# A change to a kernel

A Trainium2 kernel in Tile for eight cores. Each change is traced through the code before it is run; then its result is given, and at the end why.

## The inputs

From the reference program:

~~~python
D_MODEL = 1024
BATCH = 1
SEQ = 1024
DEPTH = 1
GRID_W = 64
CTX_LEN = 256
N_MIXERS = 2
N_A_LAYERS = (DEPTH + N_MIXERS - 1) // N_MIXERS
N_B_LAYERS = DEPTH // N_MIXERS
POOL_WINDOWS = (2, 4, 8, 16)
POOL_GROUPS = 4
POOL_GROUP_DIM = D_MODEL // POOL_GROUPS
NA_HEADS = 16
NA_HEAD_DIM = D_MODEL // NA_HEADS
WIN_H = 8
WIN_W = 16
COL_BAND = 2 * WIN_W
D_FF = 2816
CONV_W = 3
ADA_CHUNKS = 6
EPS = 1e-6
NEG_INF = -1e30
kernel_name = 'hybrid_pool_natten_dit_block'
_drawn_inputs = setup_float32
def setup_float32(seed: int = 0) -> dict:
    key = jax.random.key(0)
    ks = jax.random.split(key, 19)
    D = D_MODEL
    G = POOL_GROUP_DIM
    def nrm(k, shape, s):
        return jax.random.normal(k, shape, jnp.float32) * s
    return {
        'x': nrm(ks[0], (BATCH, SEQ, D), 1.0),
        'c': nrm(ks[1], (BATCH, D), 1.0),
        'ctx': nrm(ks[2], (BATCH, CTX_LEN, D), 1.0),
        'c_ctx': nrm(ks[3], (D,), 1.0),
        'ada_w': nrm(ks[4], (DEPTH, D, ADA_CHUNKS * D), 0.5 * D ** -0.5),
        'ada_b': nrm(ks[5], (DEPTH, ADA_CHUNKS * D), 0.02),
        'mix_pre_g': 1.0 + nrm(ks[6], (DEPTH, D), 0.05),
        'mix_post_g': 1.0 + nrm(ks[7], (DEPTH, D), 0.05),
        'ffn_pre_g': 1.0 + nrm(ks[8], (DEPTH, D), 0.05),
        'ffn_post_g': 1.0 + nrm(ks[9], (DEPTH, D), 0.05),
        'pool_w': nrm(ks[10], (N_A_LAYERS, POOL_GROUPS, G, G), G ** -0.5),
        'pool_scale': 1.0 + nrm(ks[11], (N_A_LAYERS, D), 0.1),
        'na_w_qkv': nrm(ks[12], (N_B_LAYERS, D, 3 * D), D ** -0.5),
        'na_w_o': nrm(ks[13], (N_B_LAYERS, D, D), D ** -0.5),
        'na_rpb': nrm(ks[14], (N_B_LAYERS, NA_HEADS, 2 * WIN_H - 1, 2 * WIN_W - 1), 0.5),
        'ffn_w_up': nrm(ks[15], (DEPTH, D, 2 * D_FF), D ** -0.5),
        'ffn_conv_w': nrm(ks[16], (DEPTH, CONV_W, 2 * D_FF), CONV_W ** -0.5),
        'ffn_conv_b': nrm(ks[17], (DEPTH, 2 * D_FF), 0.02),
        'ffn_w_down': nrm(ks[18], (DEPTH, D_FF, D), D_FF ** -0.5),
    }
def setup_float32(seed=0):
    import zlib
    import numpy as np
    out = dict(_drawn_inputs(seed))
    spreads = {}
    factors = {'mix_pre_g': 3.61,
     'mix_post_g': 3.759,
     'ffn_pre_g': 3.001,
     'ffn_post_g': 3.77,
     'ffn_conv_b': 7.456}
    for name, (base, spread) in spreads.items():
        noise = np.random.default_rng([zlib.crc32(name.encode()), seed]).standard_normal(out[name].shape)
        drawn = base * np.exp(spread * noise) if base else spread * noise
        out[name] = __import__('jax').numpy.asarray(drawn.astype(out[name].dtype))
    for name, factor in factors.items():
        out[name] = (out[name] * factor).astype(out[name].dtype)
    return out
def setup_inputs():
    return {k: jnp.asarray(v).astype(jnp.bfloat16) for k, v in setup_float32(0).items()}
~~~

## The kernel

This version passes the check below. Lines that stand in the diff are not repeated here, as marked.

~~~python
import contextlib
import numpy as np
import ml_dtypes
import concourse.bass as bass
from concourse import mybir
BF = mybir.dt.bfloat16
F32 = mybir.dt.float32
ACTF = mybir.ActivationFunctionType
ALU = mybir.AluOpType
AX = mybir.AxisListType
EIGHT = ("core_a", "core_b", "hbm")
EPS = 1e-6
N = 1024
D = 1024
WINS = (2, 4, 8, 16)
FF = 2816
FS = FF // 4
FT = tuple((128 * f, 128 if f < 5 else 64) for f in range(6))
UC = ((0, 256), (256, 256), (512, 192))
CB = 2 * 320
CC = 128 + 32 + 128 + 128
def input_shard_spec():
    return {
        "c": (None, EIGHT),
        "ada_w": (None, EIGHT, None),
        "ffn_w_down": (None, ("core_b", "hbm"), None),
    }
def _table():
    out = np.zeros((8, 80, CB), np.float32)
    for r in range(8):
        for s in range(2):
            lo = 512 * s + 64 * r - 8
            start = min(max(lo, 0), N - 80)
            for q in range(64):
                t = 512 * s + 64 * r + q
                for g, w in enumerate(WINS):
                    a, b = max(t - w // 2, 0), min(t + w // 2, N)
                    out[r, a - start:b - start, 320 * s + 64 * g + q] += 1.0 / (b - a)
                    out[r, t - start, 320 * s + 64 * g + q] -= 1.0
                out[r, t - start, 320 * s + 256 + q] = 1.0
    return out.astype(ml_dtypes.bfloat16)
def _consts():
    out = np.zeros((128, CC), np.float32)
    out[:, 0:128] = np.eye(128)
    for p in range(128):
        out[p, 128 + 16 * (p // 64) + p % 16] = 1.0
        for m in range(128):
            out[p, 160 + m] = float(p % 32 == m % 32)
        out[p, 288 + 32 * (p % 4) + 16 * (p // 64) + p % 64 // 4] = 1.0
    return out.astype(ml_dtypes.bfloat16)
def _masks():
    out = np.zeros((8, 128, 2, 8), np.float32)
    for r in range(8):
        if r >= 4:
            out[r, :, 0, r - 4] = 1.0
        else:
            out[r, :, 1, r + 4] = 1.0
    return out
def kernel(tc, ins, outs):
    nc = tc.nc
    groups = [list(range(8))]
    pid = nc.partition_id()
    table_d = nc.inline_tensor(_table(), name="table_c")
    const_d = nc.inline_tensor(_consts(), name="const_c")
    mask_d = nc.inline_tensor(_masks(), name="mask_c")
    x_d = ins["x"][0]
    ET = mybir.EngineType
    with tc.sbuf_pool(name="sb", bufs=1) as sb, tc.sbuf_pool(name="wk", bufs=2) as wk, \
            tc.psum_pool(name="ps", bufs=8) as ps:
        def bank(nm, dt=F32, cols=512):
            return ps.tile([128, cols], dt, name=nm, tag="ps")
        mod1 = sb.tile([128, 16], F32, name="mod1")
        mod1r = sb.tile([128, 8, 16], F32, name="mod1r")
        mod2 = sb.tile([128, 24], F32, name="mod2")
        mod2r = sb.tile([128, 8, 24], F32, name="mod2r")
        u2T = [sb.tile([128, 8, 4, 64], BF, name=f"u2T{k}") for k in range(2)]
        u2a = [sb.tile([128, 8, 4, 64], BF, name=f"u2a{k}") for k in range(2)]
        edge = sb.tile([128, 4, 12], F32, name="edge")
        edger = sb.tile([128, 8, 4, 12], F32, name="edger")
        part = [sb.tile([128, D], BF, name=f"part{i}") for i in range(4)]
        recv = [sb.tile([128, D], BF, name=f"recv{i}") for i in range(4)]
        fin = [sb.tile([128, 256], BF, name=f"fin{i}") for i in range(4)]
        ga = [sb.tile([128, 8, 256], BF, name=f"ga{i}") for i in range(4)]
        q = nc.sync
        SYNC = mybir.DependencyInfo(mybir.DependencyClass.Sync, mybir.DependencyReason.DATA)
        ordered = contextlib.ExitStack()
        ordered.enter_context(tc.manual_schedule(engines={ET.PE, ET.Activation, ET.DVE, ET.Pool, ET.SP}))
        ccol = sb.tile([128, 1], BF, name="ccol")
        with nc.allow_non_contiguous_dma(reason="one short column"):
            q.dma_start(out=ccol[:], in_=ins["c"][0].rearrange("(p o) -> p o", o=1))
        adw = sb.tile([128, 2, D], BF, name="adw")
        q.dma_start(out=adw[:], in_=ins["ada_w"][0][:, 1024:3072].rearrange("p (c n) -> p c n", c=2))
        xs = [sb.tile([80, D], BF, name=f"xs{s}") for s in range(2)]
        st0 = 8 * ((63 * pid) // 8)
        st1 = 8 * ((63 * pid + 6) // 8) + 504
        q.dma_start(out=xs[0][:], in_=x_d[bass.ds(st0, 80), :])
        q.dma_start(out=xs[1][:], in_=x_d[bass.ds(st1, 80), :])
        bnd = sb.tile([80, CB], BF, name="bnd")
        q.dma_start(out=bnd[:], in_=table_d[bass.ds(pid, 1), :, :].rearrange("o p n -> (o p) n"))
        psr = sb.tile([1, D], BF, name="psr")
        q.dma_start(out=psr[:], in_=ins["pool_scale"][0:1, :])
        cst = sb.tile([128, CC], BF, name="cst")
# ... lines 103 to 114 stand in the diff
                sem = sems.pop(0)
                inc = cc.remote_dma_broadcast_einops(dst, src, remote_sem=sem, **kw)
                cc.wait_inc(sem, inc, acquire=[dst])
            def gate(dmas, after, why):
                for d in dmas:
                    tc.add_manual_dep(d.ins, after.ins.name, SYNC, reason=why)
            negh = sb.tile([128, 2], F32, name="negh")
            nc.gpsimd.memset(negh[:], -0.5)
# ... lines 123 to 133 stand in the diff
            nc.scalar.activation(warm[:], ones[:, 0:1], ACTF.Gelu_apprx_tanh)
            nc.scalar.activation(th[:], ccol[:], ACTF.Tanh, scale=0.5)
            sg = sb.tile([128, 1], F32, name="sg")
            nc.vector.tensor_scalar(out=sg[:], in0=th[:], scalar1=0.5, scalar2=0.5, op0=ALU.mult, op1=ALU.add)
            sc = sb.tile([128, 1], BF, name="sc")
            nc.vector.tensor_tensor(out=sc[:], in0=sg[:], in1=ccol[:], op=ALU.mult)
            m1p = bank("m1p")
            for j in range(16):
                nc.tensor.matmul(m1p[:, j:j + 1], adw[:, j // 8, 128 * (j % 8):128 * (j % 8) + 128], sc[:], start=True, stop=True)
            m1c = nc.vector.tensor_copy(out=mod1[:], in_=m1p[:, 0:16])
            bcast(mod1r[:], mod1[:], repeat="R p f -> S p R f")
            adw2 = sb.tile([128, 3, D], BF, name="adw2")
            wup = [sb.tile([128, 8, 2, w], BF, name=f"wup{i}") for i, (o, w) in enumerate(UC)]
            share = pid % 4
            def load_up(i):
                o, w = UC[i]
                return [q.dma_start(out=wup[i][:, :, h, :], in_=ins["ffn_w_up"][0].rearrange("(k p) n -> p k n", p=128)
                                    [:, :, bass.ds(share * FS + (FF * h + o), w)]) for h in range(2)]
            d = [q.dma_start(out=adw2[:], in_=ins["ada_w"][0][:, 3072:6144].rearrange("p (c n) -> p c n", c=3))]
            gate(d + load_up(0), m1c, "behind the first exchange")
            xss = sb.tile([80, 2], F32, name="xss")
            junk = [sb.tile([128, D], BF, name=f"junk{i}") for i in range(2)]
# ... lines 156 to 164 stand in the diff
                pp = bank("pp")
                nc.tensor.matmul(pp[:], ones[0:1, 0:128], psr[:, 512 * h:512 * h + 512], start=True, stop=True)
                nc.scalar.copy(psb[:, 512 * h:512 * h + 512], pp[:])
            for h in range(2):
                xp = bank("xp")
                for s in range(2):
                    nc.tensor.matmul(xp[64 * s:64 * s + 64, :], bnd[:, 320 * s + 256:320 * s + 320], xs[s][:, 512 * h:512 * h + 512],
                                     start=True, stop=True)
                nc.scalar.copy(xres[:, 512 * h:512 * h + 512], xp[:])
            vps = bank("vps", BF, 80)
            nc.tensor.transpose(vps[:], V[:], ident[0:80, 0:80])
            vc = sb.tile([128, 80], F32, name="vc")
            nc.vector.tensor_copy(out=vc[:], in_=vps[:])
            bndr = sb.tile([80, 2, 4, 64], BF, name="bndr")
            for s in range(2):
                nc.vector.tensor_scalar(out=bndr[:, s].rearrange("p g t -> p (g t)"), in0=bnd[:, 320 * s:320 * s + 256],
                                        scalar1=xr[:80, s:s + 1], scalar2=None, op0=ALU.mult)
            zps = [bank(f"zps{h}") for h in range(2)]
            for k in (4, 5, 6, 7, 0, 1, 2, 3):
                for s in range(2):
                    c0 = 128 * (k % 4) + 64 * s
                    nc.tensor.matmul(zps[k // 4][:, c0:c0 + 64], xs[s][:, 128 * k:128 * k + 128], bndr[:, s, k // 2, :],
                                     start=True, stop=True)
            m1 = sb.tile([128, 16], F32, name="m1")
            nc.vector.tensor_reduce(out=m1[:], in_=mod1r[:].rearrange("p r f -> p f r"), axis=AX.X, op=ALU.add)
            nc.vector.tensor_tensor(out=m1[:], in0=m1[:], in1=vc[:, 40:56], op=ALU.add)
            s1 = sb.tile([128, 8], F32, name="s1")
# ... lines 192 to 213 stand in the diff
                    c0 = 256 * (g % 2)
# ... lines 215 to 255 stand in the diff
            s2 = sb.tile([128, 8], F32, name="s2")
            nc.vector.scalar_tensor_tensor(out=s2[:], in0=m2[:, 8:16], scalar=1.0, in1=vc[:, 16:24], op0=ALU.add, op1=ALU.mult)
            G2 = sb.tile([128, 8], F32, name="G2")
            nc.vector.tensor_tensor(out=G2[:], in0=m2[:, 16:24], in1=vc[:, 24:32], op=ALU.mult)
# ... lines 260 to 267 stand in the diff
                nc.tensor.matmul(tps[e][:, c0:c0 + 128], yG[:, 128 * k:128 * k + 128], dr[:, 1, :], start=False, stop=True)
            lastev = None
            for kh in range(2):
                for k in range(4 * kh, 4 * kh + 4):
# ... lines 272 to 278 stand in the diff
                bcast(u2a[kh][:], u2T[kh][:], rearrange="R p S k t -> S p R k t")
            cw = sb.tile([4, 2, FS], BF, name="cw")
            msk = sb.tile([128, 2, 8], F32, name="msk")
            wdn = sb.tile([128, 6, D], BF, name="wdn")
            d = [q.dma_start(out=cw[0:3], in_=ins["ffn_conv_w"][0].rearrange("j (h n) -> j h n", h=2)[:, :, bass.ds(share * FS, FS)]),
                 q.dma_start(out=cw[3:4], in_=ins["ffn_conv_b"].rearrange("j (h n) -> j h n", h=2)[:, :, bass.ds(share * FS, FS)])]
            gate(d, m2c, "behind the second exchange")
# ... lines 286 to 298 stand in the diff
                for pr in range(2):
                    n = 2 * hp + pr
                    for j in range(2):
                        for qq in range(4):
                            nc.tensor.matmul(xp[32 * qq:32 * qq + 32, 256 * pr:256 * pr + 256],
                                             (selr[:, 32 * n:32 * n + 32] if j else cst[:, 288 + 32 * n:320 + 32 * n]),
                                             (yG if j else xres)[:, 256 * qq:256 * qq + 256], start=(j == 0), stop=(j == 1),
# ... lines 306 to 314 stand in the diff
            nc.vector.tensor_copy(out=qs[:], in_=cst[:, 160:288])
            cps = bank("cps", BF, 48)
            for h in range(2):
                for f, (o, sz) in enumerate(FT):
# ... lines 319 to 327 stand in the diff
                               bass.AP(u.tensor, u.offset, [list(u.ap[0]), [510, 2], [1, 2]]))
            def taps(u, a, w, dst):
                n = u.shape[0]
                nc.scalar.activation(a, u, ACTF.Identity, scale=w[:, 1:2], bias=w[:, 3:4])
                nc.vector.scalar_tensor_tensor(out=a[:, 1:512], in0=u[:, 0:511], scalar=w[:, 0:1], in1=a[:, 1:512], op0=ALU.mult, op1=ALU.add)
            def right(u, a, w, dst):
                nc.vector.scalar_tensor_tensor(out=dst, in0=u[:, 1:512], scalar=w[:, 2:3], in1=a[:, 0:511], op0=ALU.mult, op1=ALU.add)
            def up_unit(f):
                o, sz = FT[f]
                o -= UC[f // 2][0]
                W = wup[f // 2]
                b = wk.tile([128, 512], BF, name="b")
                g = wk.tile([128, 512], BF, name="g")
                if f < 5:
                    up = [bank(f"up{h}") for h in range(2)]
                    order = [(h, k) for h in range(2) for k in range(8)]
                    if f == 0:
                        order = [(h, k) for kh in range(2) for h in range(2) for k in range(4 * kh, 4 * kh + 4)]
                    for h, k in order:
                        nc.tensor.matmul(up[h][:], W[:, k, h, o:o + 128], u2a[k // 4][:, :, k % 4, :], start=(k == 0), stop=(k == 7))
                    a = [wk.tile([128, 512], F32, name=f"a{h}") for h in range(2)]
                    for h in range(2):
                        w = cwc[:, 6 * h + f, :]
                        taps(up[h][:], a[h][:], w, None)
                        pick(up[h][:], 6 * h + f, 128)
                        right(up[h][:], a[h][:], w, (b if h else a[0])[:, 0:511])
                    nc.scalar.activation(g[:, 0:511], a[0][:, 0:511], ACTF.Gelu_apprx_tanh)
                else:
                    up = bank("up5")
                    for k in range(8):
                        for h in range(2):
                            nc.tensor.matmul(up[64 * h:64 * h + 64, :], W[:, k, h, o:o + 64], u2a[k // 4][:, :, k % 4, :],
                                             start=(k == 0), stop=(k == 7), tile_position=(0, 64 * h))
                    a = wk.tile([128, 512], F32, name="a0")
                    pick(up[0:64], 5, 64)
                    pick(up[64:128], 11, 64)
                    taps(up[:], a[:], cwc[:, 5, :], None)
                    right(up[0:64], a[0:64], cwc[0:64, 5, :], a[0:64, 0:511])
# ... lines 366 to 414 stand in the diff
                                     recv[n][:, 256 * qq:256 * qq + 256], start=True, stop=True, tile_position=(0, 32 * qq))
                ss = sb.tile([128, 1], F32, name=f"fss{n}")
# ... lines 417 to 449 stand in the diff
~~~

## The check

Each version is built for the chip and then run in the instruction-level simulator with its race detector on. The run must end, and the outputs must be finite and agree with the reference within bounds. A version can fail by a data race, a semaphore race, a deadlock, NaN or inf, wrong values, a read of memory that it has not written, or a refusal by the build. The simulator fills memory that was never written with NaN and refuses most reads of bytes that still belong to an earlier tile. Tile gives a tile its slot at its first write; tiles of one tag take their slots in the order in which the code first writes them, while other ready work may be reordered; a deadlock over slots is found when the kernel is built.

## Change 1, to the kernel above

~~~diff
--- before.py
+++ after.py
@@ -103,12 +103,12 @@
         q.dma_start(out=cst[:], in_=const_d[:, :])
         ident = cst[:, 0:128]
         V = sb.tile([80, 128], BF, name="V")
-        q.dma_start(out=V[32:80, :], in_=ins["ada_b"][0].rearrange("(k p) -> k p", p=128))
+        nc.gpsimd.dma_start(out=V[32:80, :], in_=ins["ada_b"][0].rearrange("(k p) -> k p", p=128))
         for i, nm in enumerate(("mix_pre_g", "mix_post_g", "ffn_pre_g", "ffn_post_g")):
-            q.dma_start(out=V[8 * i:8 * i + 8, :], in_=ins[nm][0].rearrange("(k p) -> k p", p=128))
+            nc.gpsimd.dma_start(out=V[8 * i:8 * i + 8, :], in_=ins[nm][0].rearrange("(k p) -> k p", p=128))
         pw = sb.tile([128, 4, 2, 256], BF, name="pw")
         q.dma_start(out=pw[:], in_=ins["pool_w"][0].rearrange("g (k p) n -> p g k n", p=128))
-        with tc.collective(replica_groups=groups, sems=14,
+        with tc.collective(replica_groups=groups, sems=15,
                            shared_outs=[t[:] for t in [mod1r, mod2r, edger] + u2a + recv + ga]) as cc:
             sems = list(cc.sems)
             def bcast(dst, src, **kw):
@@ -123,11 +123,15 @@
             ones = sb.tile([128, 512], BF, name="ones")
             nc.vector.memset(ones[:], 1.0)
             nc.gpsimd.memset(edge[:], 0.0)
-            cwc = sb.tile([128, 12, 4], F32, name="cwc")
+            cwc = sb.tile([128, 12, 5], F32, name="cwc")
             nc.gpsimd.memset(cwc[:], 0.0)
             def power(e, p, n, nm):
                 r = sb.tile([128, n], F32, name=nm)
                 nc.gpsimd.tensor_tensor(out=r[:p], in0=e, in1=negh[:p, 0:n], op=ALU.pow)
+                return r
+            def power2(e, op, scalar, p, n, nm):
+                r = sb.tile([128, n], F32, name=nm)
+                nc.gpsimd.tensor_scalar(out=r[:p], in0=e, scalar1=scalar, scalar2=-0.5, op0=op, op1=ALU.pow)
                 return r
             th = sb.tile([128, 1], F32, name="th")
             warm = sb.tile([128, 1], F32, name="warm")
@@ -156,9 +160,7 @@
             nc.scalar.activation(junk[0][:80], xs[0][:], ACTF.Square, scale=1.0 / 32, accum_out=xss[:, 0:1])
             nc.vector.scalar_tensor_tensor(out=junk[1][:80], in0=xs[1][:], scalar=1.0 / 1024, in1=xs[1][:],
                                            op0=ALU.mult, op1=ALU.mult, accum_out=xss[:, 1:2])
-            xe = sb.tile([80, 2], F32, name="xe")
-            nc.gpsimd.tensor_scalar(out=xe[:], in0=xss[:], scalar1=EPS, scalar2=1.0, op0=ALU.add, op1=ALU.mult)
-            xr = power(xe[:], 80, 2, "xr")
+            xr = power2(xss[:], ALU.add, EPS, 80, 2, "xr")
             psb = sb.tile([128, D], BF, name="psb")
             xres = sb.tile([128, D], BF, name="xres")
             for h in range(2):
@@ -192,22 +194,20 @@
             nc.vector.scalar_tensor_tensor(out=s1[:], in0=m1[:, 0:8], scalar=1.0, in1=vc[:, 0:8], op0=ALU.add, op1=ALU.mult)
             G1 = sb.tile([128, 8], F32, name="G1")
             nc.vector.tensor_tensor(out=G1[:], in0=m1[:, 8:16], in1=vc[:, 8:16], op=ALU.mult)
-            dg1 = sb.tile([128, 8, 128], BF, name="dg1")
-            for k in range(8):
-                nc.gpsimd.tensor_scalar(out=dg1[:, k, :], in0=ident, scalar1=G1[:, k:k + 1], scalar2=1.0, op0=ALU.mult, op1=ALU.mult)
+            G1c = sb.tile([128, 8], BF, name="G1c")
+            nc.vector.tensor_copy(out=G1c[:], in_=G1[:])
             pw2 = sb.tile([128, 4, 2, 256], BF, name="pw2")
             pv = psb[:].rearrange("p (g o n) -> p g o n", g=4, o=1)
-            def scale_pool(g):
-                nc.vector.tensor_tensor(out=pw2[:, g], in0=pw[:, g], in1=pv[:, g].broadcast_to([128, 2, 256]), op=ALU.mult)
+            for g, e in ((0, nc.gpsimd), (2, nc.vector), (1, nc.gpsimd), (3, nc.vector)):
+                e.tensor_tensor(out=pw2[:, g], in0=pw[:, g], in1=pv[:, g].broadcast_to([128, 2, 256]), op=ALU.mult)
             zb = sb.tile([128, 8, 128], BF, name="zb")
             for k in range(4, 8):
                 nc.scalar.activation(zb[:, k, :], zps[1][:, 128 * (k - 4):128 * (k - 4) + 128], ACTF.Copy, scale=s1[:, k:k + 1])
-            scale_pool(2)
-            scale_pool(3)
             nc.vector.tensor_tensor(out=zb[:, 0:4, :], in0=zps[0][:].rearrange("p (k t) -> p k t", k=4),
                                     in1=s1[:, 0:4].unsqueeze(2).broadcast_to([128, 4, 128]), op=ALU.mult)
-            scale_pool(0)
-            scale_pool(1)
+            sums = sb.tile([128, 4], F32, name="sums")
+            nc.vector.scalar_tensor_tensor(out=junk[1][:], in0=xres[:], scalar=1.0 / 1024, in1=xres[:], op0=ALU.mult, op1=ALU.mult,
+                                           accum_out=sums[:, 0:1])
             yps = [bank(f"yps{h}") for h in range(2)]
             def ymm(g):
                 for k in range(2):
@@ -215,41 +215,42 @@
                     nc.tensor.matmul(yps[g // 2][:, c0:c0 + 256], zb[:, 2 * g + k, :], pw2[:, g, k, :], start=(k == 0), stop=(k == 1))
             G1b = sb.tile([128, D], F32, name="G1b")
             yG = sb.tile([128, D], BF, name="yG")
-            yss = sb.tile([128, 2], F32, name="yss")
-            sums = sb.tile([128, 4], F32, name="sums")
+            yss = sb.tile([128, 3], F32, name="yss")
             gp = [bank(f"gp{h}") for h in range(2)]
+            for h in (1, 0):
+                for k in range(4):
+                    nc.tensor.matmul(gp[h][:, 128 * k:128 * k + 128], G1c[:, 4 * h + k:4 * h + k + 1].broadcast_to([128, 128]), ident,
+                                     start=True, stop=True)
+                nc.scalar.copy(G1b[:, 512 * h:512 * h + 512], gp[h][:])
             ymm(2)
             ymm(3)
             ymm(0)
             ymm(1)
-            for h in (0, 1):
-                nc.tensor.matmul(gp[h][:], ones[:, 0:128], dg1[:, 4 * h:4 * h + 4, :], start=True, stop=True)
             for h in (1, 0):
                 hs = slice(512 * h, 512 * h + 512)
                 nc.scalar.activation(junk[0][:, hs], yps[h][:], ACTF.Square, scale=1.0 / 32, accum_out=yss[:, h:h + 1])
-            nc.vector.scalar_tensor_tensor(out=junk[1][:], in0=xres[:], scalar=1.0 / 1024, in1=xres[:], op0=ALU.mult, op1=ALU.mult,
-                                           accum_out=sums[:, 0:1])
-            for h in (0, 1):
-                hs = slice(512 * h, 512 * h + 512)
-                nc.scalar.copy(G1b[:, hs], gp[h][:])
                 nc.vector.tensor_tensor(out=yG[:, hs], in0=yps[h][:], in1=G1b[:, hs], op=ALU.mult)
-            ye = sb.tile([128, 1], F32, name="ye")
-            nc.gpsimd.tensor_scalar(out=ye[:], in0=yss[:, 0:1], scalar1=yss[:, 1:2], scalar2=EPS, op0=ALU.add, op1=ALU.add)
-            r1 = power(ye[:], 128, 1, "r1")
-            nc.scalar.activation(junk[0][:], yG[:], ACTF.Square, scale=1.0 / 32, accum_out=sums[:, 1:2])
-            nc.vector.scalar_tensor_tensor(out=junk[1][:], in0=yG[:], scalar=2.0 / 1024, in1=xres[:], op0=ALU.mult, op1=ALU.mult,
-                                           accum_out=sums[:, 2:3])
+            nc.gpsimd.tensor_scalar(out=yss[:, 2:3], in0=yss[:, 1:2], scalar1=EPS, scalar2=1.0, op0=ALU.add, op1=ALU.mult)
+            nc.gpsimd.tensor_scalar(out=sums[:, 3:4], in0=sums[:, 0:1], scalar1=EPS, scalar2=1.0, op0=ALU.add, op1=ALU.mult)
+            r1 = power2(yss[:, 0:1], ALU.add, yss[:, 2:3], 128, 1, "r1")
             m2p = bank("m2p")
             for j in range(24):
                 nc.tensor.matmul(m2p[:, j:j + 1], adw2[:, j // 8, 128 * (j % 8):128 * (j % 8) + 128], sc[:], start=True, stop=True)
             m2c = nc.scalar.copy(mod2[:], m2p[:, 0:24])
             bcast(mod2r[:], mod2[:], repeat="R p f -> S p R f")
             gate(load_up(1), m2c, "behind the second exchange")
+            nc.scalar.activation(junk[0][:], yG[:], ACTF.Square, scale=1.0 / 32, accum_out=sums[:, 1:2])
+            nc.vector.scalar_tensor_tensor(out=junk[1][:], in0=yG[:], scalar=2.0 / 1024, in1=xres[:], op0=ALU.mult, op1=ALU.mult,
+                                           accum_out=sums[:, 2:3])
+            def spin(n):
+                dummy = bank("dummy")
+                for _ in range(n):
+                    nc.tensor.matmul(dummy[:], ones[:, 0:128], ones[:], start=True, stop=True)
+            spin(6)
             t2 = sb.tile([128, 2], F32, name="t2")
             nc.gpsimd.tensor_scalar(out=t2[:, 0:1], in0=sums[:, 1:2], scalar1=r1[:], scalar2=sums[:, 2:3], op0=ALU.mult, op1=ALU.add)
-            nc.gpsimd.tensor_scalar(out=t2[:, 1:2], in0=t2[:, 0:1], scalar1=r1[:], scalar2=sums[:, 0:1], op0=ALU.mult, op1=ALU.add)
-            nc.gpsimd.tensor_scalar(out=t2[:, 0:1], in0=t2[:, 1:2], scalar1=0.0, scalar2=EPS, op0=ALU.max, op1=ALU.add)
-            r2 = power(t2[:, 0:1], 128, 1, "r2")
+            nc.gpsimd.tensor_scalar(out=t2[:, 1:2], in0=t2[:, 0:1], scalar1=r1[:], scalar2=sums[:, 3:4], op0=ALU.mult, op1=ALU.add)
+            r2 = power2(t2[:, 1:2], ALU.max, EPS, 128, 1, "r2")
             m2 = sb.tile([128, 24], F32, name="m2")
             nc.vector.tensor_reduce(out=m2[:], in_=mod2r[:].rearrange("p r f -> p f r"), axis=AX.X, op=ALU.add)
             nc.vector.tensor_tensor(out=m2[:], in0=m2[:], in1=vc[:, 56:80], op=ALU.add)
@@ -260,8 +261,8 @@
             dr = sb.tile([128, 2, 128], BF, name="dr")
             nc.vector.tensor_scalar(out=dr[:, 0, :], in0=ident, scalar1=r2[:], scalar2=None, op0=ALU.mult)
             nc.vector.tensor_scalar(out=dr[:, 1, :], in0=ident, scalar1=r2[:], scalar2=r1[:], op0=ALU.mult, op1=ALU.mult)
-            tps = [bank(f"tps{h}") for h in range(2)]
-            where = {k: (k // 2 % 2, 128 * (k % 2 + 2 * (k // 4))) for k in range(8)}
+            tps = [bank(f"tps{h}", F32, 256) for h in range(4)]
+            where = {k: (k // 2, 128 * (k % 2)) for k in range(8)}
             for k in (0, 2, 1, 3, 4, 6, 5, 7):
                 e, c0 = where[k]
                 nc.tensor.matmul(tps[e][:, c0:c0 + 128], xres[:, 128 * k:128 * k + 128], dr[:, 0, :], start=True, stop=False)
@@ -272,7 +273,7 @@
                     e, c0 = where[k]
                     src = tps[e][:, c0:c0 + 128].rearrange("p (t o i) -> p t o i", t=2, o=1).broadcast_to([128, 2, 4, 64])
                     dst = u2T[kh][:, :, k % 4, :].rearrange("p (t o) i -> p t o i", t=2)
-                    if e == 0:
+                    if e % 2 == 0:
                         nc.scalar.activation(dst, src, ACTF.Identity, scale=s2[:, k:k + 1], bias=m2[:, k:k + 1])
                     else:
                         lastev = nc.vector.tensor_scalar(out=dst, in0=src, scalar1=s2[:, k:k + 1], scalar2=m2[:, k:k + 1], op0=ALU.mult, op1=ALU.add)
@@ -286,13 +287,13 @@
             d = load_up(2)
             d.append(q.dma_start(out=msk[:], in_=mask_d[bass.ds(pid, 1)].rearrange("o p a r -> (o p) a r")))
             d.append(q.dma_start(out=wdn[:, 0:5, :], in_=ins["ffn_w_down"][0][0:640].rearrange("(k p) n -> p k n", p=128)))
-            d.append(q.dma_start(out=wdn[:64, 5, :], in_=ins["ffn_w_down"][0][640:704]))
+            for h in range(2):
+                d.append(q.dma_start(out=wdn[64 * h:64 * h + 64, 5, 0:512], in_=ins["ffn_w_down"][0][640:704, 512 * h:512 * h + 512]))
             gate(d, lastev, "behind the row exchange")
             selr = sb.tile([128, 128], BF, name="selr")
             nc.vector.tensor_scalar(out=selr[:], in0=cst[:, 288:416], scalar1=r1[:], scalar2=None, op0=ALU.mult)
-            dg2 = sb.tile([128, 8, 128], BF, name="dg2")
-            for k in range(8):
-                nc.vector.tensor_scalar(out=dg2[:, k, :], in0=ident, scalar1=G2[:, k:k + 1], scalar2=None, op0=ALU.mult)
+            G2c = sb.tile([128, 8], BF, name="G2c")
+            nc.vector.tensor_copy(out=G2c[:], in_=G2[:])
             x1q = sb.tile([128, 4, 256], BF, name="x1q")
             for hp in range(2):
                 xp = bank("xqp")
@@ -306,9 +307,11 @@
                                              tile_position=(0, 32 * qq))
                 nc.scalar.copy(x1q[:, 2 * hp:2 * hp + 2, :].rearrange("p a c -> p (a c)"), xp[:])
             gq = bank("gq")
-            for qq in range(4):
-                nc.tensor.matmul(gq[32 * qq:32 * qq + 32, 0:256], ones[:, 0:32], dg2[:, 2 * qq:2 * qq + 2, :], start=True, stop=True,
-                                 tile_position=(0, 32 * qq))
+            for k in range(2):
+                for qq in range(4):
+                    nc.tensor.matmul(gq[32 * qq:32 * qq + 32, 128 * k:128 * k + 128],
+                                     G2c[:, 2 * qq + k:2 * qq + k + 1].broadcast_to([128, 32]), ident, start=True, stop=True,
+                                     tile_position=(0, 32 * qq))
             G2q = sb.tile([128, 256], F32, name="G2q")
             nc.vector.tensor_copy(out=G2q[:], in_=gq[:, 0:256])
             qs = sb.tile([128, 128], F32, name="qs")
@@ -319,9 +322,11 @@
                     c = 4 * (6 * h + f)
                     nc.tensor.transpose(cps[:sz, c:c + 4], cw[:, h, o:o + sz], ident[0:4, 0:4])
             nc.tensor.transpose(cps[64:128, 20:24], cw[:, 1, 640:704], ident[0:4, 0:4])
-            cv = cwc[:].rearrange("p a j -> p (a j)")
-            nc.vector.tensor_copy(out=cv[:, 0:44], in_=cps[:, 0:44])
-            nc.vector.tensor_copy(out=cv[0:64, 44:48], in_=cps[0:64, 44:48])
+            cq = cps[:].rearrange("p (a j) -> p a j", j=4)
+            nc.vector.tensor_copy(out=cwc[:, 0:11, 0:4], in_=cq[:, 0:11, :])
+            nc.vector.tensor_copy(out=cwc[0:64, 11, 0:4], in_=cq[0:64, 11, :])
+            nc.vector.tensor_copy(out=cwc[:, :, 4], in_=cwc[:, :, 0])
+            spin(5)
             hT = sb.tile([128, 6, 512], BF, name="hT")
             def pick(u, c, sz):
                 nc.scalar.copy(edge[:sz, :, c].rearrange("p (a b) -> p a b", a=2),
@@ -366,49 +371,52 @@
                     right(up[64:128], a[64:128], cwc[64:128, 5, :], b[0:64, 0:511])
                     nc.scalar.activation(g[:64, 0:511], a[0:64, 0:511], ACTF.Gelu_apprx_tanh)
                 nc.vector.tensor_tensor(out=hT[:sz, f, 0:511], in0=g[:sz, 0:511], in1=b[:sz, 0:511], op=ALU.mult)
+                if f == 5:
+                    nc.vector.tensor_tensor(out=hT[64:128, f, 0:511], in0=g[:64, 0:511], in1=b[:64, 0:511], op=ALU.mult)
+            def view(t, o, *dims):
+                return bass.AP(t.tensor, t[:].offset + o, [list(t[:].ap[0])] + [list(x) for x in dims])
             def edges():
                 bcast(edger[:], edge[:], repeat="R p a c -> S p R a c")
                 pre = sb.tile([128, 2, 12], F32, name="pre")
-                tmp = sb.tile([128, 12], F32, name="tmp")
-                hm = sb.tile([128, 12, 8], F32, name="hm")
-                halo = sb.tile([128, 2, 12], F32, name="halo")
+                tmp = sb.tile([128, 2, 12], F32, name="tmp")
+                hm = sb.tile([128, 2, 12, 4], F32, name="hm")
+                ge = sb.tile([128, 2, 6], F32, name="ge")
                 P = nc.gpsimd
-                def mac(dst, x, w, first):
-                    if first:
-                        P.tensor_tensor(out=dst, in0=x, in1=w, op=ALU.mult)
-                    else:
-                        P.tensor_tensor(out=tmp[:], in0=x, in1=w, op=ALU.mult)
-                        P.tensor_tensor(out=dst, in0=dst, in1=tmp[:], op=ALU.add)
-                for e, (own, nxt, wn) in enumerate(((0, 1, 2), (3, 2, 0))):
-                    mac(pre[:, e, :], edge[:, own, :], cwc[:, :, 1], True)
-                    P.tensor_tensor(out=pre[:, e, :], in0=pre[:, e, :], in1=cwc[:, :, 3], op=ALU.add)
-                    mac(pre[:, e, :], edge[:, nxt, :], cwc[:, :, wn], False)
-                for e, (slot, wf) in enumerate(((3, 0), (0, 2))):
-                    P.tensor_tensor(out=hm[:], in0=edger[:, :, slot, :].rearrange("p r c -> p c r"),
-                                    in1=msk[:, e, :].unsqueeze(1).broadcast_to([128, 12, 8]), op=ALU.mult)
-                    for w in (4, 2, 1):
-                        P.tensor_tensor(out=hm[:, :, 0:w], in0=hm[:, :, 0:w], in1=hm[:, :, w:2 * w], op=ALU.add)
-                    mac(pre[:, e, :], hm[:, :, 0], cwc[:, :, wf], False)
-                ge = sb.tile([128, 2, 6], F32, name="ge")
+                P.tensor_tensor(out=pre[:], in0=view(edge, 0, (36, 2), (1, 12)), in1=view(cwc, 1, (0, 2), (5, 12)), op=ALU.mult)
+                P.tensor_tensor(out=pre[:], in0=pre[:], in1=view(cwc, 3, (0, 2), (5, 12)), op=ALU.add)
+                P.tensor_tensor(out=tmp[:], in0=view(edge, 12, (12, 2), (1, 12)), in1=view(cwc, 2, (2, 2), (5, 12)), op=ALU.mult)
+                P.tensor_tensor(out=pre[:], in0=pre[:], in1=tmp[:], op=ALU.add)
+                for e in range(2):
+                    P.tensor_tensor(out=hm[:, e], in0=edger[:, 4 * e:4 * e + 4, 3 - 3 * e, :].rearrange("p r c -> p c r"),
+                                    in1=msk[:, e, 4 * e:4 * e + 4].unsqueeze(1).broadcast_to([128, 12, 4]), op=ALU.mult)
+                for w in (2, 1):
+                    P.tensor_tensor(out=hm[:, :, :, 0:w], in0=hm[:, :, :, 0:w], in1=hm[:, :, :, w:2 * w], op=ALU.add)
+                P.tensor_tensor(out=tmp[:], in0=hm[:, :, :, 0], in1=view(cwc, 0, (2, 2), (5, 12)), op=ALU.mult)
+                P.tensor_tensor(out=pre[:], in0=pre[:], in1=tmp[:], op=ALU.add)
                 return pre, ge
             def edges2(pre, ge):
                 nc.scalar.activation(ge[:], pre[:, :, 0:6], ACTF.Gelu_apprx_tanh)
-                for e in range(2):
-                    nc.gpsimd.tensor_tensor(out=hT[:, :, 511 * e], in0=ge[:, e, :], in1=pre[:, e, 6:12], op=ALU.mult)
+                nc.vector.tensor_tensor(out=view(hT, 0, (511, 2), (512, 6)), in0=ge[:], in1=pre[:, :, 6:12], op=ALU.mult)
+                nc.vector.tensor_tensor(out=bass.AP(hT.tensor, hT[64:128].offset + 2560, [list(hT[64:128].ap[0]), [511, 2]]),
+                                        in0=ge[0:64, :, 5], in1=pre[0:64, :, 11], op=ALU.mult)
             ov = outs[0][0].rearrange("(t r m n) (q c) -> n q t m r c", t=2, r=8, n=4, q=4)
             dps = {}
-            def down(n, f0, f1):
+            def down(n, fs, hs=(0, 1)):
                 if n not in dps:
                     dps[n] = [bank(f"dp{h}") for h in range(2)]
-                for h in range(2):
-                    for f in range(f0, f1):
-                        sz = FT[f][1]
-                        nc.tensor.matmul(dps[n][h][:], hT[:sz, f, n::4], wdn[:sz, f, 512 * h:512 * h + 512], start=(f == 0), stop=(f == 5))
+                for f in fs:
+                    for h in hs:
+                        if f < 5:
+                            nc.tensor.matmul(dps[n][h][:], hT[:, f, n::4], wdn[:, f, 512 * h:512 * h + 512], start=(f == 0), stop=False)
+                        else:
+                            nc.tensor.matmul(dps[n][h][:], hT[64 * h:64 * h + 64, f, n::4], wdn[64 * h:64 * h + 64, f, 0:512],
+                                             start=False, stop=True, tile_position=(64 * h, 0))
             def push(n):
                 nc.scalar.copy(part[n][:, 0:512], dps[n][0][:])
                 nc.vector.tensor_copy(out=part[n][:, 512:1024], in_=dps[n][1][:])
                 bcast(recv[n][:], part[n][:], rearrange="R (S p) n -> S (R p) n")
-            def finish(n):
+            fins = {}
+            def total(n):
                 fp = bank("fp")
                 for qq in range(4):
                     nc.tensor.matmul(fp[32 * qq:32 * qq + 32, 0:256], cst[:, 128:160],
@@ -417,33 +425,41 @@
                 nc.scalar.activation(junk[0][:, 0:256], fp[:, 0:256], ACTF.Square, scale=1.0 / 32, accum_out=ss[:])
                 t3 = sb.tile([128, 256], F32, name=f"t3{n}")
                 nc.vector.tensor_tensor(out=t3[:], in0=fp[:, 0:256], in1=G2q[:], op=ALU.mult)
+                fins[n] = ss, t3
+            def finish(n):
+                ss, t3 = fins[n]
                 tp = bank("tp")
                 nc.tensor.matmul(tp[:, 0:1], qs[:], ss[:], start=True, stop=True)
                 e3 = sb.tile([128, 1], F32, name=f"e3{n}")
                 nc.vector.tensor_scalar(out=e3[:], in0=tp[:, 0:1], scalar1=EPS, scalar2=None, op0=ALU.add)
                 r3 = power(e3[:], 128, 1, f"r3{n}")
                 nc.vector.scalar_tensor_tensor(out=fin[n][:], in0=t3[:], scalar=r3[:], in1=x1q[:, n, :], op0=ALU.mult, op1=ALU.add)
-                bcast(ga[n][:], fin[n][:], repeat="R p n -> S p R n")
+                for p0, p1 in ((0, 64), (64, 128)) if n == 3 else ((0, 128),):
+                    bcast(ga[n][p0:p1], fin[n][p0:p1], repeat="R p n -> S p R n")
                 for qq in range(4):
-                    for t in range(2):
-                        p0 = 32 * qq + 16 * t
-                        nc.sync.dma_start(out=ov[n, qq, t], in_=ga[n][p0:p0 + 16])
+                    nc.sync.dma_start(out=ov[n, qq], in_=ga[n][32 * qq:32 * qq + 32])
             for f in range(6):
                 up_unit(f)
             pre, ge = edges()
-            down(1, 0, 4)
-            down(2, 0, 4)
-            down(1, 4, 6)
+            down(1, range(4))
+            down(2, range(4))
+            down(1, (4, 5))
             push(1)
-            down(2, 4, 6)
+            down(2, (4, 5))
+            edges2(pre, ge)
             push(2)
-            edges2(pre, ge)
-            down(0, 0, 6)
+            down(0, range(3))
+            total(1)
+            down(0, (3, 4, 5))
+            finish(1)
+            total(2)
             push(0)
-            finish(1)
-            down(3, 0, 6)
+            down(3, range(2))
+            finish(2)
+            down(3, (2, 3, 4, 5))
             push(3)
-            finish(2)
+            total(0)
             finish(0)
+            total(3)
             finish(3)
         ordered.close()
~~~

### Trace

1. Hunks in diff order.
   - `V` loads move to the Pool queue; `sems` goes 14 to 15.
   - `cwc` goes to [128,12,5]; `power2` is new.
   - `xr` is formed by one Pool instruction.
   - `dg1` gives way to `G1c`; the four `pw2` scalings split over Pool and DVE.
   - The `gp` matmuls come before `ymm`; the `yss`/`sums` algebra changes; `spin(6)` is new.
   - `tps` becomes four 256-column tiles.
   - `wdn` chunk 5 is loaded as two column halves on two partition halves.
   - `dg2` gives way to `G2c`; `gq` takes eight matmuls.
   - `cwc` column 4 copies column 0; `spin(5)` is new.
   - `hT[64:128,5]` gets a copy; `edges`, `edges2` and `down` are rewritten.
   - `finish` is split into `total` and `finish`, with two broadcasts for n=3, one output DMA per `qq`, and a new tail order.

2. Semaphores. Each `bcast` pops one. Printed calls are mod1r, mod2r, u2a twice, edger, recv four times, and ga for n=0,1,2 once and n=3 twice: 14. The old count was 13 against 14, so the one spare is kept at 15. Each slice has its own semaphore and its own `acquire=[dst]`, so the increments of ga[3][0:64] cannot meet the wait for ga[3][64:128]. Closed.

3. `power2`. `xr` = (xss+EPS)^-0.5, the old value. `yss[:, 2:3]` = yss1+EPS is written before `r1` = (yss0+yss[2])^-0.5 reads it. `sums[:, 3:4]` = sums0+EPS, then t2[1] = t2[0]*r1 + sums3, and `r2` takes max with EPS. The old form was max(v,0)+EPS and the new one is max(v+EPS,EPS), which is the same. Pool operands are all SBUF, scalars are F32 [128,1], and same-engine hazards are synchronised by the framework. sums columns 0, 1, 2 are all written before the t2 lines. Closed.

4. `G1c` as stationary operand. out[m,n] = sum over p of G1c[p]*I[p,n] = G1c[n], in every row m. The old path rounded ident*G1 to bf16 in `dg1`, so rounding is equal. The four writes for one `gp[h]` go to columns 0, 128, 256 and 384 of one bank, each `start=True`. Does the later start destroy the earlier result? The Trainium skill's PSUM page says the first-matmul flag clears bits and not data, and nothing accumulates there. For `gq`, k=0,1 write columns 0 and 128 on quadrant qq, with column 2*qq+k of G2c, the same map as the old `dg2[:, 2*qq:2*qq+2]`. Closed.

5. `pw2`. Pool does groups 0 and 1, DVE groups 2 and 3. All operands are SBUF, `psb` is copied by ACT earlier, and `ymm` reads follow. zb 4..7 comes from ACT and 0..3 from DVE, before `ymm`. ACT's order is zb, G1b halves, squares; `gp` needs only G1c. No PE wait points to something later on PE.

6. PSUM slots, eight. First-write order: m1p1, pp2-3, xp4-5, vps6, zps1 7, zps0 8, gp1 9, gp0 10, yps1 11, yps0 12, m2p13, dummy14, tps 15-18, xqp 19-20, gq21, cps22, dummy23, up 24-34. Tile n needs n-8 at worst: tps0 waits for zps1 (read by the zb activations), tps2 and tps3 for gp1 and gp0 (G1b copies), xqp for yps (square and yG), gq for m2p (`m2c`), cps for dummy14, whose last accessor is its own matmul, and dummy23 for tps0, evacuated by ACT before. All those readers stand earlier and need no later PE work.

7. Tail slots: dp of n=1 35-36, n=2 37-38, n=0 39-40, fp1 41, tp1 42, fp2 43, dp of n=3 44-45, tp2 46, fp0 47, tp0 48, fp3 49, tp3 50. fp2 needs 35, freed by `push(1)`; 45 and 46 need 37 and 38, freed by `push(2)`; 47 and 48 need 39 and 40, freed by `push(0)`. Each push precedes in code. `total(1)` halts PE in mid `down(0)` until recv[1] comes, but every core has issued `push(1)` before that, and its inputs do not depend on `down(0)`. No cycle.

8. `tps`. `where` sends k to bank k//2, column 0 or 128. k=0 starts and stops in bank 0 before k=1 starts there. `e % 2 == 0` keeps ACT for k=0,1,4,5 and DVE for 2,3,6,7. Closed.

9. `cwc`. `cq[:, 0:11, :]` reads cps columns 0..43; columns 20..23 on partitions 64..127 come from the extra transpose. Index 11 on 64..127 stays zero from the memset. Column 4 is copied after both writes. Taps still read 0..3. Closed.

10. `edges`. edge rows: offset 0 step 36 gives slots 0 and 3; offset 12 step 12 gives 1 and 2. Weights: offset 2 step 2 gives 2 and 4 (a copy of 0), old (2,0); offset 0 step 2 gives 0 and 2, old (0,2). Halo: e=0 reads ranks 0..3 slot 3, e=1 ranks 4..7 slot 0; `_masks` is nonzero only at r-4 in 0..3 for the first and r+4 in 4..7 for the second. Folding 4 by w=2,1 is complete.

11. `edges2`. Strides 511 and 512 give hT[:, f, 0] and [:, f, 511]. It also writes junk to hT[64:128,5]; is that NaN? edge and cwc are initialised there, so it is finite, and the next DVE instruction overwrites it from partitions 0..63 (offset 2560 = 5*512). The two SBUF inputs both start at partition 0. Columns 0 and 511 are used only by n=0 and n=3, whose `down` comes after; n=1 and n=2 read 1..509 and 2..510.

12. `down` f=5. h=0 uses rows 0..63 into dp0; h=1 uses rows 64..127 into dp1, with wdn[64:128,5,0:512] = source columns 512..1023. hT[64:128,5] was copied in `up_unit`. Could two row tiles collide in a bank, against which the skill's PSUM page warns? In the 64-row mode dp0 sees only tile 0 and dp1 only tile 64. The earlier writes to each bank are full-array matmuls. `start` falls on f=0 only, included in every first call. Closed.

13. Output DMA. `ov[n, qq]` is [2,16,8,256]; `ga[n][32 * qq:32 * qq + 32]` is [32,8,256]. Element counts agree at 65,536 and order agrees: partition 16t+m, then r, then c. Every other printed DMA gives equal shapes. Does the builder take a rank-4 destination with t and m unmergeable (16*4 rows is not 512) against a rank-3 source? The source keeps partitions in dim 0; a source split as (2,16) would meet the DMA page's warning about non-leading partition steps. The printed lines show no refusal and the Trainium skill does not give a shape rule here. This stays open as the main risk.

14. Remaining. The moved `V` loads are plain DMAs, legal on Pool. The second half of wdn chunk 5 columns is never read. The ga[3] halves cover all four qq slices.

15. Weighing: semaphores, slots, halo algebra and row tiles close. The riskiest new access is `ov[n, qq]` from `ga[n][32 * qq:32 * qq + 32]`, equal in count and order, with builder acceptance unseen. The next is `hT[64 * h:64 * h + 64, f, n::4]`, closed by the f == 5 copy in `up_unit` and the second write in `edges2`. The forecast is a pass, with a refusal by the build as the alternative.

Verdict before the run: it passes the check (chance of passing: 66 in 100).

### Result

The version was refused by the build.

~~~text
AssertionError: tensor_scalar on nc.gpsimd: op0=add and op1=pow must each be one of bypass, add, subtract, mult, max, min, is_equal, is_gt, is_ge, is_le, is_lt, the Pool engine's TENSOR_SCALAR op set (neuron-cc: NCC_IXCG966 "Instruction engine check failed (Pool)"; a bit-vector op pair is a Vector-engine-only form there, NCC_IBIR766). not_equal and the bit-vector ops run on nc.vector.tensor_scalar; divide, pow, mod and abs_max on neither engine's tensor_scalar
~~~

## Trying a fix

The build refuses a `tensor_scalar` on `nc.gpsimd` whose pair is op0=add, op1=pow: `pow` is outside the Pool engine's `TENSOR_SCALAR` set, and the message says that neither engine's `tensor_scalar` has it. The new helper `power2` sets this off with `op1=ALU.pow`; its first call, for `xr`, passes `ALU.add`. The calls for `r1` (add) and `r2` (max) share the same line and would be refused too. The old `power` raised to -0.5 with a Pool `tensor_tensor` against `negh`, which passed. A repair has to supply the power in that form, after the add or max in a legal pair. Changing the body of `power2` mends all three calls and keeps their algebra; no other printed `tensor_scalar` uses `pow`.

~~~diff
--- before.py
+++ after.py
@@ -132,5 +132,6 @@
             def power2(e, op, scalar, p, n, nm):
                 r = sb.tile([128, n], F32, name=nm)
-                nc.gpsimd.tensor_scalar(out=r[:p], in0=e, scalar1=scalar, scalar2=-0.5, op0=op, op1=ALU.pow)
+                nc.gpsimd.tensor_scalar(out=r[:p], in0=e, scalar1=scalar, scalar2=1.0, op0=op, op1=ALU.mult)
+                nc.gpsimd.tensor_tensor(out=r[:p], in0=r[:p], in1=negh[:p, 0:n], op=ALU.pow)
                 return r
             th = sb.tile([128, 1], F32, name="th")
~~~

Add or max with mult is in the listed set, and `tensor_tensor` with `pow` is the form that passed before. The widths 2, 1 and 1 fit the two columns of `negh`; the in-place read matches element for element, on the same partitions, and Tile orders it. No tile or semaphore is added. The refusal came early in the build, so a later fault may have been hidden, above all the four-dimensional output DMA of step 13. A pass is still likelier. Chance of passing: 73 in 100.

The patched version was refused by the build.

~~~text
ValueError: Unable to balance aps with more than 3 dims for APs out and ga1_133 with shapes [2, 16, 8, 256] and [32, 8, 1, 256]; aps [[524288, 2], [4096, 16], [65536, 8], [1, 256]] and [[2048, 32], [256, 8], [1, 1], [1, 256]]
Generated at kernel.py:441
ant_traceback:   File "test.py", line 546, in test_kernel
_ret = kernel(tc, ins, outs)
File "kernel.py", line 455, in kernel
finish(1)
File "kernel.py", line 441, in finish
nc.sync.dma_start(out=ov[n, qq], in_=ga[n][32 * qq:32 * qq + 32])
I-762:  SP DMACopy wait:S[DMAHW5_88]>=32 wait:S[DMAHOSTGEN0_88]>=48 wait:S[collective_7_88]>=16 out=[sym_ap(out)] in=[sym_ap(ga1_133)] queue=qSPDynamicHW mode=Copy oob_is_err=True cce_op=AluOpType.bypass single_packet=False ant_dge_precooked=False  update:S[DMAHW5_88]+=16 layer=timed_kernel
~~~

### A second try, on top of the first

The first fault is gone: the build now passes every `power2` call and stops at line 441, in `finish(1)`, on another fault that the first one hid, the open risk of step 13. The destination `ov[n, qq]` has shape [2, 16, 8, 256] with steps 524288, 4096, 65536 and 1. No neighbouring pair merges: t would need a step of 16*4096 = 65536, m one of 8*65536 = 524288, r one of 256. So four dimensions remain, and balancing allows three. Change 1 set this off by dropping the `t` loop and its index. Splitting the source into [2, 16] would leave the destination at four. A repair has to fix t per DMA; the old pair of DMAs does so, and the row map of `ov` forces the two pieces.

~~~diff
--- before.py
+++ after.py
@@ -439,5 +439,7 @@
                     bcast(ga[n][p0:p1], fin[n][p0:p1], repeat="R p n -> S p R n")
                 for qq in range(4):
-                    nc.sync.dma_start(out=ov[n, qq], in_=ga[n][32 * qq:32 * qq + 32])
+                    for t in range(2):
+                        p0 = 32 * qq + 16 * t
+                        nc.sync.dma_start(out=ov[n, qq, t], in_=ga[n][p0:p0 + 16])
             for f in range(6):
                 up_unit(f)
~~~

Each DMA now joins [16, 8, 256] to [16, 8, 256], the form that passed before. Each 16-partition slice lies within one half of `ga[3]`, so one of the two broadcasts covers it, and the `p0` of the broadcast loop is no longer needed when it is rebound. The simulator run remains unseen: the row tiles of `down`, the semaphores and the unread `dummy` banks. The trace closes these by number and order, so a pass is likelier. Chance of passing: 77 in 100.

The patched version passed the check.

The run confirms that both refusals are gone and that the rest of change 1 passes together; no hunk was tested alone, and the patched version was not run on a chip. The patch cures both faults for the check. It gives up the one-instruction power, since each `power2` call issues two Pool instructions, and the single output DMA per `qq`. The loop over `t` mends all four values of `n`. Neither repair was the only one, as "has to" in the tries suggests: the power can also be a ScalarE `Sqrt` with a VectorE reciprocal, by the Trainium skill's ScalarE page, and fixing m instead of t would also leave the destination at no more than three dimensions, with sixteen DMAs per `qq` in place of two.

## Why change 1 failed

Each op of a Pool `tensor_scalar` must come from the instruction's own list, which the first message prints; pow is legal in neither engine's `tensor_scalar`. Before the change the `xe` line used add and mult, and `power` applied `ALU.pow` through `tensor_tensor`.

The run after that repair showed a second fault, with a rule of its own: the two sides of a DMA must balance in at most three dimensions after neighbours that fit have merged. `ov` is a rearranged view of rows "(t r m n)" whose axes stand in the order t, m, r, c, so none of them merge. The old loop indexed `t` and left m, r and c, which is three. The source was never the obstacle: its partitions stay in dim 0, and its size-1 dimension adds nothing.

On a chip. The build refuses this version, so no program exists and nothing reaches a chip.

The trace in hindsight. Step 3 went wrong. It proved the algebra of `power2` and then checked operands ("Pool operands are all SBUF, scalars are F32 [128,1]"), hazards and write order; the pair `op0=op, op1=ALU.pow` was never tested as an operation. The exact op list is in the message only, but the printed code gave the hint: the passing `power` applies `ALU.pow` through `tensor_tensor` with a tile memset to -0.5, while the Pool `tensor_scalar` lines printed from the passing kernel use only mult, add or max. The old `xe` step even pads with `scalar2=1.0, op1=ALU.mult`.

Step 13 named the `ov[n, qq]` DMA as the main risk, saw that t and m do not merge, and left it open; the second run shows that it was a real fault, hidden by the first. Step 15 ranked it first and still forecast a pass. The kernel's own loop over `t` was a hint that the destination needed the split.

Step 2's count of 14 broadcasts against 15 semaphores is right.

To carry over. When a change moves an operation into another instruction or onto another engine, check each op against the set that this engine accepts in that instruction; `ALU.pow` accepted in `nc.gpsimd.tensor_tensor` says nothing about `tensor_scalar`. When a change joins several DMAs into one, count the dimensions that are left on each side after merging: equal element counts and order are not enough.
